# Storing the updated sample SSM states: issuing queue and its hand-off to the expert weight loads

A Trainium2 kernel in raw Bass, reviewed for correctness before it was run.

## The reference

~~~python
import math
import jax, jax.numpy as jnp
from jax import lax
import numpy as np
D_MODEL = 1024
BATCH = 1
SEQ = 256
DEPTH = 1
DEC_BATCH = 8
DEC_SEQ = 4
PAST_LEN = 1024
PAGE_SIZE = 128
SSD_HEADS = 16
SSD_HEAD_DIM = 64
SSD_INNER = SSD_HEADS * SSD_HEAD_DIM
SSD_GROUPS = 2
SSD_STATE = 128
SSD_CONV = 4
SSD_CHUNK = 128
CONV_DIM = SSD_INNER + 2 * SSD_GROUPS * SSD_STATE
ATT_HEADS = 8
ATT_HEAD_DIM = 64
ATT_WIDTH = ATT_HEADS * ATT_HEAD_DIM
DILATED_PATTERNS = ((128, 1), (512, 4), (2048, 16))
MAX_WINDOW = 2048
ATT_BLOCK = 128
MIX_WIDTH = SSD_INNER + ATT_WIDTH
IN_WIDTH = SSD_INNER + CONV_DIM + SSD_HEADS + 3 * ATT_WIDTH
N_EXPERTS = 32
TOP_K = 4
D_EXPERT = D_MODEL
SWIGLU_LIMIT = 7.0
SWIGLU_ALPHA = 1.702
MOE_BLOCK = 128
NORM_EPS = 1e-5
kernel_name = 'hymba_ssd_dilated_swa_moe_step'
def rmsnorm(x, g):
    xf = x.astype(jnp.float32)
    y = xf * lax.rsqrt(jnp.mean(xf * xf, axis=-1, keepdims=True) + NORM_EPS)
    return (y * g.astype(jnp.float32)).astype(x.dtype)
def alibi_slopes():
    return jnp.exp2(-8.0 * jnp.arange(1, ATT_HEADS + 1, dtype=jnp.float32) / ATT_HEADS)
def split_in(u):
    o = 0
    parts = []
    for w in (SSD_INNER, CONV_DIM, SSD_HEADS, ATT_WIDTH, ATT_WIDTH, ATT_WIDTH):
        parts.append(u[..., o:o + w])
        o += w
    return parts
def causal_dwconv(xp, w, b):
    L = xp.shape[1] - (SSD_CONV - 1)
    out = b
    for j in range(SSD_CONV):
        out = out + xp[:, j:j + L] * w[j]
    return out
def segsum(a):
    T = a.shape[-1]
    ab = jnp.broadcast_to(a[..., :, None], a.shape + (T,))
    strict = jnp.tril(jnp.ones((T, T), bool), -1)
    cs = jnp.cumsum(jnp.where(strict, ab, 0.0), axis=-2)
    return jnp.where(jnp.tril(jnp.ones((T, T), bool)), cs, -jnp.inf)
def ssd_chunked(xh, dt, A, Bg, Cg, init_state, chunk):
    b, L, H, P = xh.shape
    G, N = Bg.shape[2], Bg.shape[3]
    E = H // G
    c = L // chunk
    X = (xh * dt[..., None]).reshape(b, c, chunk, G, E, P)
    dA = (dt * A).reshape(b, c, chunk, G, E).transpose(0, 1, 3, 4, 2)
    Bc = Bg.reshape(b, c, chunk, G, N)
    Cc = Cg.reshape(b, c, chunk, G, N)
    cs = jnp.cumsum(dA, axis=-1)
    Lmat = jnp.exp(segsum(dA))
    CB = jnp.einsum('bclgn,bcsgn->bcgls', Cc, Bc)
    y_diag = jnp.einsum('bcgels,bcsgep->bclgep', CB[:, :, :, None] * Lmat, X)
    decay_states = jnp.exp(cs[..., -1:] - cs).transpose(0, 1, 4, 2, 3)
    states = jnp.einsum('bclgn,bclgep->bcgepn', Bc, X * decay_states[..., None])
    states = jnp.concatenate([init_state.reshape(b, G, E, P, N)[:, None], states], axis=1)
    tot = jnp.pad(cs[..., -1].transpose(0, 2, 3, 1), ((0, 0), (0, 0), (0, 0), (1, 0)))
    decay_chunk = jnp.exp(segsum(tot))
    new_states = jnp.einsum('bgezc,bcgepn->bzgepn', decay_chunk, states)
    prev_states, final = new_states[:, :-1], new_states[:, -1]
    y_off = jnp.einsum('bclgn,bcgepn->bclgep', Cc, prev_states) * jnp.exp(cs).transpose(0, 1, 4, 2, 3)[..., None]
    y = (y_diag + y_off).reshape(b, L, H, P)
    return y, final.reshape(b, H, P, N)
def ssd_branch(z, xbc_act, dt_raw, init_state, dt_bias, a_log, d_skip, ssd_norm):
    b, L, _ = xbc_act.shape
    f32 = jnp.float32
    gn = SSD_GROUPS * SSD_STATE
    xh = xbc_act[..., :SSD_INNER].reshape(b, L, SSD_HEADS, SSD_HEAD_DIM).astype(f32)
    Bg = xbc_act[..., SSD_INNER:SSD_INNER + gn].reshape(b, L, SSD_GROUPS, SSD_STATE).astype(f32)
    Cg = xbc_act[..., SSD_INNER + gn:].reshape(b, L, SSD_GROUPS, SSD_STATE).astype(f32)
    dt = jax.nn.softplus(dt_raw.astype(f32) + dt_bias.astype(f32))
    A = -jnp.exp(a_log.astype(f32))
    chunk = SSD_CHUNK if L % SSD_CHUNK == 0 else L
    y, final = ssd_chunked(xh, dt, A, Bg, Cg, init_state.astype(f32), chunk)
    y = y + d_skip.astype(f32)[:, None] * xh
    y = y.reshape(b, L, SSD_INNER) * jax.nn.silu(z.astype(f32))
    yg = y.reshape(b, L, SSD_GROUPS, SSD_INNER // SSD_GROUPS)
    yg = yg * lax.rsqrt(jnp.mean(yg * yg, axis=-1, keepdims=True) + NORM_EPS)
    return yg.reshape(b, L, SSD_INNER) * ssd_norm.astype(f32), final
def merge_by_denominator(outs, lses):
    w = jax.nn.softmax(jnp.stack(lses, 0), axis=0)
    return jnp.einsum('pblh,pblhe->blhe', w, jnp.stack(outs, 0))
def dilated_attn_prompt(q, k, v, slopes):
    b, S, H, e = q.shape
    scale = ATT_HEAD_DIM ** -0.5
    outs, lses = [], []
    for window, dil in DILATED_PATTERNS:
        span = window // dil
        sc = S // dil
        nb = -(-sc // ATT_BLOCK)
        pad = nb * ATT_BLOCK - sc
        def to_blocks(t):
            t = t.reshape(b, sc, dil, H, e).transpose(0, 2, 1, 3, 4)
            t = jnp.pad(t, ((0, 0), (0, 0), (0, pad), (0, 0), (0, 0)))
            return t.reshape(b, dil, nb, ATT_BLOCK, H, e)
        def with_prev(t):
            prev = jnp.pad(t[:, :, :-1], ((0, 0), (0, 0), (1, 0), (0, 0), (0, 0), (0, 0)))
            return jnp.concatenate([prev, t], axis=3)
        qb = to_blocks(q)
        kk = with_prev(to_blocks(k))
        vv = with_prev(to_blocks(v))
        s = jnp.einsum('brnqhe,brnkhe->brnhqk', qb, kk) * scale
        qi = jnp.arange(ATT_BLOCK)[:, None] + ATT_BLOCK
        kj = jnp.arange(2 * ATT_BLOCK)[None, :]
        delta = qi - kj
        blk = jnp.arange(nb)[:, None, None]
        valid = (delta >= 0) & (delta <= span) & (blk * ATT_BLOCK + kj - ATT_BLOCK >= 0)
        bias = -slopes[:, None, None] * (dil * delta).astype(jnp.float32)[None]
        s = jnp.where(valid[:, None], s + bias, -jnp.inf)
        lse = jax.nn.logsumexp(s, axis=-1)
        o = jnp.einsum('brnhqk,brnkhe->brnqhe', jnp.exp(s - lse[..., None]), vv)
        o = o.reshape(b, dil, nb * ATT_BLOCK, H, e)[:, :, :sc].transpose(0, 2, 1, 3, 4).reshape(b, S, H, e)
        lse = lse.transpose(0, 1, 2, 4, 3).reshape(b, dil, nb * ATT_BLOCK, H)[:, :, :sc]
        lse = lse.transpose(0, 2, 1, 3).reshape(b, S, H)
        outs.append(o)
        lses.append(lse)
    return merge_by_denominator(outs, lses)
def dilated_attn_decode(q, k_all, v_all, slopes):
    T = q.shape[1]
    M = k_all.shape[1] - T
    scale = ATT_HEAD_DIM ** -0.5
    outs, lses = [], []
    for window, dil in DILATED_PATTERNS:
        steps = jnp.arange(window // dil + 1)
        idx = M + jnp.arange(T)[:, None] - dil * steps[None, :]
        valid = idx >= 0
        idx_c = jnp.maximum(idx, 0)
        kg = k_all[:, idx_c]
        vg = v_all[:, idx_c]
        s = jnp.einsum('bthe,btkhe->bthk', q, kg) * scale
        bias = -slopes[:, None] * (dil * steps).astype(jnp.float32)[None, :]
        s = jnp.where(valid[:, None, :], s + bias, -jnp.inf)
        lse = jax.nn.logsumexp(s, axis=-1)
        outs.append(jnp.einsum('bthk,btkhe->bthe', jnp.exp(s - lse[..., None]), vg))
        lses.append(lse)
    return merge_by_denominator(outs, lses)
def token_mixer(hn, conv_prev, ssm_prev, win_k_prev, win_v_prev, slopes,
                w_in, conv_w, conv_b, dt_bias, a_log, d_skip, ssd_norm, att_norm, w_out):
    b, L, _ = hn.shape
    f32 = jnp.float32
    z, xbc, dt_raw, q, k, v = split_in(hn @ w_in)
    xbc_ext = jnp.concatenate([conv_prev.astype(xbc.dtype), xbc], axis=1)
    new_conv = xbc_ext[:, -(SSD_CONV - 1):]
    xbc_act = jax.nn.silu(causal_dwconv(xbc_ext, conv_w, conv_b))
    y_ssd, new_ssm = ssd_branch(z, xbc_act, dt_raw, ssm_prev, dt_bias, a_log, d_skip, ssd_norm)
    q = q.reshape(b, L, ATT_HEADS, ATT_HEAD_DIM).astype(f32)
    k = k.reshape(b, L, ATT_HEADS, ATT_HEAD_DIM).astype(f32)
    v = v.reshape(b, L, ATT_HEADS, ATT_HEAD_DIM).astype(f32)
    if win_k_prev is None:
        o = dilated_attn_prompt(q, k, v, slopes)
        keep = min(MAX_WINDOW, L)
        new_k, new_v = k[:, L - keep:], v[:, L - keep:]
    else:
        k_all = jnp.concatenate([win_k_prev.astype(f32), k], axis=1)
        v_all = jnp.concatenate([win_v_prev.astype(f32), v], axis=1)
        o = dilated_attn_decode(q, k_all, v_all, slopes)
        new_k, new_v = k, v
    o = rmsnorm(o.reshape(b, L, ATT_WIDTH), att_norm)
    y = jnp.concatenate([y_ssd, o], axis=-1) @ w_out
    return y, new_conv, new_ssm, new_k, new_v
def moe_ffn(xf, router_w, router_b, w1, b1, w2, b2):
    n_tok, d = xf.shape
    logits = (xf @ router_w).astype(jnp.float32) + router_b.astype(jnp.float32)
    top_val, top_idx = lax.top_k(logits, TOP_K)
    gates = jax.nn.softmax(top_val, axis=-1)
    n_asg = n_tok * TOP_K
    e_flat = top_idx.reshape(-1)
    tok_flat = jnp.arange(n_asg, dtype=jnp.int32) // TOP_K
    order = jnp.argsort(e_flat)
    e_sorted = e_flat[order]
    counts = jnp.bincount(e_flat, length=N_EXPERTS)
    padded = (counts + MOE_BLOCK - 1) // MOE_BLOCK * MOE_BLOCK
    pad_end = jnp.cumsum(padded)
    pad_start = pad_end - padded
    start = jnp.cumsum(counts) - counts
    dest = pad_start[e_sorted] + jnp.arange(n_asg, dtype=jnp.int32) - start[e_sorted]
    n_blocks = -(-n_asg // MOE_BLOCK) + N_EXPERTS
    n_slots = n_blocks * MOE_BLOCK
    slot_tok = jnp.full((n_slots,), n_tok, jnp.int32).at[dest].set(tok_flat[order])
    slot_gate = jnp.zeros((n_slots,), jnp.float32).at[dest].set(gates.reshape(-1)[order])
    block_expert = jnp.minimum(
        jnp.searchsorted(pad_end, jnp.arange(n_blocks, dtype=pad_end.dtype) * MOE_BLOCK, side='right'),
        N_EXPERTS - 1)
    x_pad = jnp.concatenate([xf, jnp.zeros((1, d), xf.dtype)], axis=0)
    xs = x_pad[slot_tok].reshape(n_blocks, MOE_BLOCK, d)
    def expert_block(args):
        xb, e = args
        hcat = xb @ w1[e] + b1[e]
        x_glu = jnp.minimum(hcat[:, ::2], SWIGLU_LIMIT)
        x_lin = jnp.clip(hcat[:, 1::2], -SWIGLU_LIMIT, SWIGLU_LIMIT)
        g = x_glu * jax.nn.sigmoid(SWIGLU_ALPHA * x_glu) * (x_lin + 1.0)
        return g @ w2[e] + b2[e]
    ys = lax.map(expert_block, (xs, block_expert))
    ys = ys.reshape(n_slots, d).astype(jnp.float32) * slot_gate[:, None]
    return jnp.zeros((n_tok + 1, d), jnp.float32).at[slot_tok].add(ys)[:n_tok]
def channel_mixer(hn, router_w, router_b, w1, b1, w2, b2):
    b, L, d = hn.shape
    return moe_ffn(hn.reshape(b * L, d), router_w, router_b, w1, b1, w2, b2).reshape(b, L, d)
def setup_inputs(seed: int = 0) -> dict:
    key = jax.random.key(seed)
    ks = jax.random.split(key, 24)
    f32 = jnp.float32
    buf = min(MAX_WINDOW, PAST_LEN)
    def nrm(k, shape, scale):
        return scale * jax.random.normal(k, shape, f32)
    dt0 = jnp.exp(jax.random.uniform(ks[7], (DEPTH, SSD_HEADS), f32, math.log(1e-3), math.log(1e-1)))
    return {
        'x_prompt': nrm(ks[0], (BATCH, SEQ, D_MODEL), 1.0),
        'x_sample': nrm(ks[1], (DEC_BATCH, DEC_SEQ, D_MODEL), 1.0),
        'state_conv': nrm(ks[2], (DEPTH, DEC_BATCH, SSD_CONV - 1, CONV_DIM), 1.0),
        'state_ssm': nrm(ks[3], (DEPTH, DEC_BATCH, SSD_HEADS, SSD_HEAD_DIM, SSD_STATE), 0.5),
        'cache_win_k': nrm(ks[4], (DEPTH, DEC_BATCH, buf, ATT_HEADS, ATT_HEAD_DIM), 1.0),
        'cache_win_v': nrm(ks[5], (DEPTH, DEC_BATCH, buf, ATT_HEADS, ATT_HEAD_DIM), 1.0),
        'norm_mix': 1.0 + nrm(ks[6], (DEPTH, D_MODEL), 0.02),
        'w_in': nrm(ks[8], (DEPTH, D_MODEL, IN_WIDTH), D_MODEL ** -0.5),
        'conv_w': nrm(ks[9], (DEPTH, SSD_CONV, CONV_DIM), SSD_CONV ** -0.5),
        'conv_b': nrm(ks[10], (DEPTH, CONV_DIM), 0.02),
        'dt_bias': dt0 + jnp.log(-jnp.expm1(-dt0)),
        'a_log': jnp.log(jax.random.uniform(ks[11], (DEPTH, SSD_HEADS), f32, 1.0, 16.0)),
        'd_skip': 1.0 + nrm(ks[12], (DEPTH, SSD_HEADS), 0.1),
        'ssd_norm': 1.0 + nrm(ks[13], (DEPTH, SSD_INNER), 0.02),
        'att_norm': 1.0 + nrm(ks[14], (DEPTH, ATT_WIDTH), 0.02),
        'w_out': nrm(ks[15], (DEPTH, MIX_WIDTH, D_MODEL), MIX_WIDTH ** -0.5),
        'norm_ffn': 1.0 + nrm(ks[16], (DEPTH, D_MODEL), 0.02),
        'router_w': nrm(ks[17], (DEPTH, D_MODEL, N_EXPERTS), D_MODEL ** -0.5),
        'router_b': nrm(ks[18], (DEPTH, N_EXPERTS), 0.01),
        'w1': nrm(ks[19], (DEPTH, N_EXPERTS, D_MODEL, 2 * D_EXPERT), D_MODEL ** -0.5),
        'b1': nrm(ks[20], (DEPTH, N_EXPERTS, 2 * D_EXPERT), 0.01),
        'w2': nrm(ks[21], (DEPTH, N_EXPERTS, D_EXPERT, D_MODEL), D_EXPERT ** -0.5),
        'b2': nrm(ks[22], (DEPTH, N_EXPERTS, D_MODEL), 0.01),
        'norm_final': 1.0 + nrm(ks[23], (D_MODEL,), 0.02),
    }
def reference(x_prompt, x_sample, state_conv, state_ssm, cache_win_k, cache_win_v,
              norm_mix, w_in, conv_w, conv_b, dt_bias, a_log, d_skip, ssd_norm, att_norm, w_out,
              norm_ffn, router_w, router_b, w1, b1, w2, b2, norm_final):
    slopes = alibi_slopes()
    hp, hs = x_prompt, x_sample
    bp = x_prompt.shape[0]
    conv_p, ssm_p, k_p, v_p = [], [], [], []
    conv_s, ssm_s, k_s, v_s = [], [], [], []
    for l in range(DEPTH):
        mix_w = (w_in[l], conv_w[l], conv_b[l], dt_bias[l], a_log[l], d_skip[l], ssd_norm[l], att_norm[l], w_out[l])
        ffn_w = (router_w[l], router_b[l], w1[l], b1[l], w2[l], b2[l])
        zero_conv = jnp.zeros((bp, SSD_CONV - 1, CONV_DIM), hp.dtype)
        zero_ssm = jnp.zeros((bp, SSD_HEADS, SSD_HEAD_DIM, SSD_STATE), jnp.float32)
        m, c, s, k, v = token_mixer(rmsnorm(hp, norm_mix[l]), zero_conv, zero_ssm, None, None, slopes, *mix_w)
        hp = hp + m
        hp = hp + channel_mixer(rmsnorm(hp, norm_ffn[l]), *ffn_w)
        conv_p.append(c); ssm_p.append(s); k_p.append(k); v_p.append(v)
        m, c, s, k, v = token_mixer(rmsnorm(hs, norm_mix[l]), state_conv[l], state_ssm[l],
                                    cache_win_k[l], cache_win_v[l], slopes, *mix_w)
        hs = hs + m
        hs = hs + channel_mixer(rmsnorm(hs, norm_ffn[l]), *ffn_w)
        conv_s.append(c); ssm_s.append(s); k_s.append(k); v_s.append(v)
    y_prompt = rmsnorm(hp, norm_final)
    y_sample = rmsnorm(hs, norm_final)
    return (y_prompt, y_sample,
            jnp.stack(conv_p), jnp.stack(ssm_p), jnp.stack(k_p), jnp.stack(v_p),
            jnp.stack(conv_s), jnp.stack(ssm_s), jnp.stack(k_s), jnp.stack(v_s))
_drawn_inputs = setup_inputs
def setup_inputs(seed=0):
    import zlib
    import numpy as np
    out = dict(_drawn_inputs(seed))
    spreads = {}
    factors = {'b1': 8.0, 'b2': 8.0, 'norm_final': 2.903}
    for name, (base, spread) in spreads.items():
        noise = np.random.default_rng([zlib.crc32(name.encode()), seed]).standard_normal(out[name].shape)
        drawn = base * np.exp(spread * noise) if base else spread * noise
        out[name] = __import__('jax').numpy.asarray(drawn.astype(out[name].dtype))
    for name, factor in factors.items():
        out[name] = (out[name] * factor).astype(out[name].dtype)
    return out
~~~

## The kernel before

This version passed the check below.

Parts that the change does not touch are left out, as marked.

~~~python
from contextlib import ExitStack
import numpy as np
import concourse.bass as bass
from concourse import mybir
F32 = mybir.dt.float32
BF16 = mybir.dt.bfloat16
I32 = mybir.dt.int32
U32 = mybir.dt.uint32
ALU = mybir.AluOpType
ACT = mybir.ActivationFunctionType
AX_X = mybir.AxisListType.X
P = 128
D = 1024
KT = D // P
SEQ = 256
DB, DT = 8, 4
NS = DB * DT
TOK = SEQ + NS
ROWS = [P, P, NS]
PAST = 1024
H, HP, N = 16, 64, 128
SSD = H * HP
G = 2
CONV = 4
CD = SSD + 2 * G * N
CT = CD // P
AH, AE = 8, 64
AW = AH * AE
MIX = SSD + AW
IN_W = SSD + CD + H + 3 * AW
NE, TOPK = 32, 4
PAIRS = NE // 2
F2 = 2 * D
LIMIT, ALPHA, EPS = 7.0, 1.702, 1e-5
PATTERNS = ((128, 1), (512, 4), (2048, 16))
NEG = -1e30
C = 64
MAX_PASS = -(-TOK // C)
SLOT = 2048
RING = 12
MIX_RING = 5
MIX_BASE = RING - MIX_RING
W1_ROWS = 2
W2_ROWS = 4
UNITS = 8
PER_EXPERT = 6
TURN = 4
# ... lines 48 to 51 left out
TILES = ([("q", i, Q0 + i * P) for i in range(4)] + [("k", i, K0 + i * P) for i in range(4)]
         + [("v", i, V0 + i * P) for i in range(4)] + [("x", i, X0 + i * P) for i in range(CT)]
         + [("z", i, Z0 + i * P) for i in range(8)])
NT = len(TILES)
NAT = [n for n, (kind, i, _) in enumerate(TILES) if kind in "kvz" or (kind == "x" and i < 10)]
XP = 3 + SEQ + DB * (3 + DT)
XS0 = 3 + SEQ
XC = XP - 3
def shape_constants():
# ... lines 61 to 75 left out
    put("slot", np.tile(r % C + 1, (P, 1)))
# ... lines 77 to 81 left out
    put("expert", np.tile(np.arange(NE), (P, 1)))
    put("expert_row", (r[:, None] % NE) == (np.arange(NE + 2) % NE)[None, :])
    put("thresholds", np.tile(C * np.arange(1, MAX_PASS), (P, 1)))
# ... lines 85 to 87 left out
    put("seq_cols", np.tile(((s[None, :] // DT) == np.arange(DB)[:, None]).reshape(1, -1), (P, 1)))
# ... lines 89 to 113 left out
CONSTS, CONST_AT, BIAS_OLD, BIAS_PROMPT = shape_constants()
# ... lines 115 to 195 left out
STEPS = mixer_steps()
NAT_ON_DVE = [i for i in range(len(NAT)) if i < 8 and i % 2 == 0]
NAT_ON_ACT = [i for i in range(len(NAT)) if i not in NAT_ON_DVE]
# ... lines 199 to 205 left out
ITEMS = ring_items()
LAST_W_OUT = MIX // P // 2 - 1
TILE_ORDER = (0, 2, 1)
CHUNK_ORDER = (2, 0, 1)
CHUNK_TURN = {c: i + 1 for i, c in enumerate(CHUNK_ORDER)}
BATCHES = [(2, 0)] + [(c, hb) for c in range(2) for hb in range(4)]
ROUNDS = [(g, half, pair) for half in range(2) for g in range(G) for pair in range(2)]
ITEM_AT = {item: n for n, item in enumerate(ITEMS)}
def hymba_step(nc, a, o):
    ctx = ExitStack()
    with ctx:
        sems = {}
        def sem(name):
            if name not in sems:
                sems[name] = ctx.enter_context(nc.semaphore(name))
            return sems[name]
        ring = ctx.enter_context(nc.sbuf_tensor("ring", [P, RING * SLOT], F32))
        WORDS = 28500
        own = ctx.enter_context(nc.sbuf_tensor("own", [P, WORDS], F32))
        ps = ctx.enter_context(nc.psum_tensor("ps", [P, 8, 512], F32))
# ... lines 226 to 302 left out
        conv_o = r_kn[0:59, :]
        state = work[:, 0:DB * 8 * N].rearrange("p (b g j n) -> p b g j n", b=DB, g=G, j=4)
        w0 = DB * 8 * N
        stT = [work[:, w0 + 3 * i * SSD:w0 + (3 * i + 1) * SSD] for i in range(2)]
# ... lines 307 to 317 left out
        GM = [sub(r_v, SSD, 2 * P)] * 2 + [rows_small[:, 0:G * NS]]
# ... lines 319 to 334 left out
        S2 = d3(sub(r_xbcP, 384, 3 * 2 * C), 2 * C)
        sel = d3(sub(r_xbcP, 768, C).bitcast(BF16), C)
        GT = sub(r_xbcP, 832, TOK)
        gT = sub(r_xbcP, 1120, 512)
        ysb = sub(r_xbcP, 1632, D)
        rt = sub(r_xbcP, 2656, 892)
        xg, xl, sg, gg = (sub(r_xbcT, i * 512, 512) for i in range(4))
        nfin = sub(r_xbcT, 2048, D)
        b1p = sub(r_Bcw, 0, F2 // 2).bitcast(BF16)
        b1s = sub(r_xn, 0, F2)
        b1_mid = sub(r_xn, F2, F2 // 2).bitcast(BF16)
        posm = d3(sub(rt, 0, 3 * (NE + 2)), NE + 2)
        gate = d3(sub(rt, 102, 3 * (NE + 2)), NE + 2)
        mask = d3(sub(rt, 204, 96), 32)
        logit = d3(sub(rt, 300, 96), 32)
        top8 = d3(sub(rt, 396, 24), 8)
        idx8 = d3(sub(rt, 420, 24), 8)
        idxf = d3(sub(rt, 444, 24), 8)
        e4 = d3(sub(rt, 468, 12), TOPK)
        rs1 = sub(rt, 480, 3)
        passes = sub(rt, 484, 8)
        passes_i = rt[0:1, 492:493].bitcast(I32)
        more_i = rt[0:1, 493:494].bitcast(I32)
        eq = sub(rt, 500, 3 * TOPK * NE).rearrange("p (i j e) -> p i j e", i=3, j=TOPK)
        def le(c):
            return const("le") if c < 2 else const("le_s", NS)
        def gt(c):
            return const("gt") if c < 2 else const("gt_s", NS)
        def same(c):
            return const("ones") if c < 2 else const("same_s", NS)
        def cols(c):
            return slice(P * c, P * c + ROWS[c])
        def stat2(hd, which):
            return st4[:, 8 * which + hd:8 * which + hd + 1]
        block = ctx.enter_context(nc.Block())
        def slot(n):
            return ring[:, n * SLOT:(n + 1) * SLOT]
        def mix_used(eng, n):
            kind, i = ITEMS[n][0], ITEMS[n][1]
            if kind == "w_in":
                eng.wait_ge(sem("w_used"), i // 2 + 1)
            elif kind == "k":
                eng.wait_ge(sem("k_used"), 2 * i + ITEMS[n][2] + 1)
            else:
                eng.wait_ge(sem("v_used"), i + 1)
        def mix_slot(item):
            return MIX_BASE + ITEM_AT[item] % MIX_RING
        def mix_full(eng, item):
            eng.wait_ge(sem(f"slot_full{mix_slot(item)}"), 16 * (ITEM_AT[item] // MIX_RING + 1))
        MIX_LOADS = [len([item for item in ITEMS if mix_slot(item) == s]) for s in range(RING)]
        def w_out_slot(i):
            return MIX_BASE - 1 if i == LAST_W_OUT else mix_slot(("w_out", i))
        UNIT_SLOTS = (0, 2, None, 4, None, 6, 8, 10)
        def unit(u):
            s = UNIT_SLOTS[u]
            return spare[u // 2 - 1] if s is None else ring[:, s * SLOT:(s + 2) * SLOT]
        def unit_full(u):
            s = UNIT_SLOTS[u]
            return sem("spare_full%d" % (u // 2 - 1)) if s is None else sem(f"slot_full{s}")
        def unit_of(e, j):
            return (PER_EXPERT * e + j) % UNITS
        def unit_base(u):
            return 0 if UNIT_SLOTS[u] is None else moe_base(UNIT_SLOTS[u])
        def moe_base(s):
            if s == w_out_slot(LAST_W_OUT):
                return 16
            return 16 * MIX_LOADS[s]
        MIX_TURNS = [(0, 0, 0), (0, 1, 3), (0, 2, 0), (2, 0, 1), (1, 0, 0), (1, 1, 1), (1, 2, 0)]
        MIX_ON_ACT = [t for t in MIX_TURNS if t[1] == 1]
        MIX_ON_DVE = [t for t in MIX_TURNS if t[1] != 1]
        def wait_mixT(eng, c, q):
            turn = [t for t in MIX_TURNS if t[:2] == (c, q)][0]
            if turn in MIX_ON_ACT:
                eng.wait_ge(sem("mixT_act"), MIX_ON_ACT.index(turn) + 1)
            else:
                eng.wait_ge(sem("mixT_dve"), MIX_ON_DVE.index(turn) + 1)
        def h_bank(c, half):
            return 6 if c == 2 else 2 + 2 * c + half
        LOGIT_BANK = {0: 2, 2: 1, 1: 2}
        PREFIX_BANK = {0: 3, 2: 0, 1: 3}
        XT_BANK = {(0, 0): 2, (0, 1): 3, (2, 0): 0, (1, 0): 4, (1, 1): 5}
        HEAD_SELECTIONS = 5
        FINAL_BANKS = (slice(6, 8), slice(1, 3), slice(3, 6, 2))
        def wait_proj_out(eng, n):
            if n % 2 == 0:
                eng.wait_ge(sem("proj_out_act"), n // 2 + 1)
            else:
                eng.wait_ge(sem("proj_out_dve"), n // 2 + 1)
        def wait_nat_out(eng, i):
            if i in NAT_ON_DVE:
                eng.wait_ge(sem("nat_out_dve"), NAT_ON_DVE.index(i) + 1)
            else:
                eng.wait_ge(sem("nat_out_act"), NAT_ON_ACT.index(i) + 1)
        UT = [n for n in NAT if TILES[n][0] in "vz"]
        zeroed = sem("zeroed")
        @block.sync
        def _(sp):
            sp.dma_start(h[:, 0:2, :], a["x_prompt"][0].rearrange("(i p) d -> p i d", p=P)).then_inc(sem("x_in"), 16)
            sp.dma_start(h[0:NS, 2, :], a["x_sample"].rearrange("b t d -> (b t) d")).then_inc(sem("x_in"), 16)
            sp.dma_start(consts[:, 2 * P:], a["consts"][:, 2 * P:]).then_inc(sem("const_in"), 16)
            w_in = a["w_in"][0].rearrange("(k p) c -> p k c", p=P)
            w_out = a["w_out"][0].rearrange("(k p) c -> p k c", p=P)
            for n, item in enumerate(ITEMS):
                s = mix_slot(item)
                if n == MIX_RING:
                    sp.dma_start(w_dt, a["w_in"][0].rearrange("(k p) c -> p k c", p=P)[:, :, DT0:DT0 + H]).then_inc(sem("small_w_in"), 16)
                    sp.dma_start(w_router, a["router_w"][0].rearrange("(k p) c -> p k c", p=P)).then_inc(sem("small_w_in"), 16)
                    for row in range(W1_ROWS):
                        sp.dma_start(rows_small[32 + (KT // W1_ROWS) * row:32 + (KT // W1_ROWS) * (row + 1), 0:P],
                                     a["norm_ffn"][0].rearrange("(s p o) -> o s p", p=P, o=W1_ROWS)[row], allow_slow_non_contiguous=True).then_inc(sem("small_w_in"), 16)
                if item == ("v", 12):
                    sp.wait_ge(sem("conv_o"), 3)
                    sp.dma_start(o["conv_prompt"], conv_o[0:3]).then_inc(sem("conv_out"), 16)
                    for q in range(DB):
                        sp.dma_start(o["conv_sample"][q], conv_o[7 * q + 7:7 * q + 10, :]).then_inc(sem("conv_out"), 16)
                if item == ("w_out", 0):
                    sp.wait_ge(sem("conv_out"), 16 * (DB + 1))
                    for b in range(DB):
                        if b == 6:
                            sp.wait_ge(sem("go_ps"), 2)
                        sp.dma_start(state[:, b].rearrange("p g j n -> p g (j n)"),
                                     a["state_ssm"][0, b].rearrange("h p n -> (h p) n").rearrange("(g p j) n -> p g (j n)", g=G, j=4)).then_inc(sem("states_in"), 16)
                if n >= MIX_RING:
                    mix_used(sp, n - MIX_RING)
                if item[0] == "w_in":
                    c0 = TILES[item[1]][2]
                    dst, src = d3(slot(s), 2 * P), w_in[:, :, c0:c0 + 2 * P]
                elif item[0] == "w_out":
                    dst, src = d3(slot(s), D), w_out[:, 2 * item[1]:2 * item[1] + 2, :]
                elif item[0] == "k":
                    dst, src = slot(s), a["cache_win_k"][0, item[1]].rearrange("(p k) h e -> p (k h e)", k=8)[:, SLOT * item[2]:SLOT * item[2] + SLOT]
                else:
                    grp, t = item[1] // 8, item[1] % 8
                    dst, src = d3(slot(s), AW), a["cache_win_v"][0, 4 * grp:4 * grp + 4, t * P:t * P + P].rearrange("b p h e -> p b (h e)")
                sp.dma_start(dst, src).then_inc(sem(f"slot_full{s}"), 16)
            sp.wait_ge(sem("M_ready"), len(BATCHES))
            sp.dma_start(d3(slot(w_out_slot(LAST_W_OUT)), D), w_out[:, 2 * LAST_W_OUT:2 * LAST_W_OUT + 2, :]).then_inc(sem(f"slot_full{w_out_slot(LAST_W_OUT)}"), 16)
            def store_states(half):
                sp.wait_ge(sem("state_new"), 16 * half + 16)
                for b in range(4 * half, 4 * half + 4):
                    sp.dma_start(o["ssm_sample"][b].rearrange("h p n -> (h p) n").rearrange("(g p j) n -> p g (j n)", g=G, j=4),
                                 state[:, b].rearrange("p g j n -> p g (j n)")).then_inc(sem("ssm_s_out"), 16)
            w1 = a["w1"][0].rearrange("e (s p o) c -> e s p (o c)", p=P, o=W1_ROWS)
            w2 = a["w2"][0].rearrange("e (s p o) c -> e s p (o c)", p=P, o=W2_ROWS)
            def unit_load(e, r, j):
                u = unit_of(r, j)
                src = w1[bass.ds(e, 1), j] if j < KT // W1_ROWS else w2[bass.ds(e, 1), j - KT // W1_ROWS]
                sp.dma_start(unit(u), src.rearrange("e p c -> p (e c)")).then_inc(unit_full(u), 16)
            def turn_loads(e, before):
                for r in range(TURN):
                    for j in range(PER_EXPERT):
                        sp.wait_ge(sem("expert_slot_used"), before + 2 * (PER_EXPERT * r + j) - 2)
                        unit_load(e + r, r, j)
            sp.wait_ge(sem("yd_ps"), len(BATCHES))
            for part in range(3):
                sp.dma_start(b1s[NE * part:NE * part + NE, :], a["b1"][0]).then_inc(sem("b1_rows_in"), 16)
            for n in [3, 0, 4, 2, 1] + list(range(5, PER_EXPERT * TURN)):
                e, j = n // PER_EXPERT, n % PER_EXPERT
                if n == 0:
                    store_states(0)
                    sp.wait_ge(sem("ssm_s_out"), 16 * 4)
                elif n == 2:
                    sp.wait_ge(sem("y_sums"), 9)
                    sp.wait_ge(sem("fin_out"), 16)
                elif n == 1:
                    store_states(1)
                    sp.wait_ge(sem("ssm_s_out"), 16 * 8)
                elif n == 4:
                    sp.wait_ge(sem("mixT_ps"), len(MIX_TURNS))
                elif n > 4:
                    sp.wait_ge(sem("expert_slot_used"), 2 * n - 2)
                unit_load(e, e, j)
            with sp.Fori(1, NE // TURN) as q:
                turn_loads(q * TURN, q * (2 * PER_EXPERT * TURN))
            sp.wait_ge(sem("passes_ready"), 1)
            npass = sp.value_load(passes_i, min_val=1, max_val=MAX_PASS)
            with sp.If(npass > 1):
                with sp.Fori(1, npass) as p:
                    with sp.Fori(0, NE // TURN) as q:
                        turn_loads(q * TURN, (p * (NE // TURN) + q) * (2 * PER_EXPERT * TURN))
            y_prompt = o["y_prompt"].rearrange("(i p) d -> i p d", p=P)
            for i in range(2):
                sp.wait_ge(sem("y_final"), i + 1)
                sp.dma_start(y_prompt[i], h[:, i, :]).then_inc(sem("y_out"), 16)
            sp.wait_ge(sem("y_final"), 3)
            sp.dma_start(o["y_sample"], h[0:NS, 2, :]).then_inc(sem("y_out"), 16)
            sp.wait_ge(sem("y_out"), 48)
        @block.gpsimd
        def _(pool):
            nc.gpsimd.memset(xbcP[:, :, 0:3], 0.0).then_inc(zeroed, 1)
            nc.gpsimd.memset(dts, 0.0).then_inc(zeroed, 1)
            nc.gpsimd.memset(stat[:, 60:61], EPS)
            nc.gpsimd.memset(stat[:, 0:24], 1.0).then_inc(zeroed, 1)
            pool.wait_ge(sem("ident_in"), 16)
            nc.gpsimd.tensor_copy(four_times.rearrange("p m (q c) -> p m q c", q=4), d3(ident, 32).unsqueeze(2).broadcast_to([P, 4, 4, 32])).then_inc(zeroed, 1)
            for name, src, i0 in (("k", k_nat, 0), ("v", v, 4)):
                for i in range(i0, i0 + 4):
                    wait_nat_out(pool, i)
                pool.dma_start(o[name + "_prompt"].rearrange("(i p) h e -> p i (h e)", p=P), src[:, 0:2, :]).then_inc(sem("kv_out"), 16)
                pool.dma_start(o[name + "_sample"].rearrange("t h e -> t (h e)"), src[0:NS, 2, :]).then_inc(sem("kv_out"), 16)
            dA = dts[:, 48:96]
            dt = dts[:, 0:48]
            pool.wait_ge(sem("dt_ready"), 1)
            pool.wait_ge(sem("conv_out_ps"), 3)
            for i in range(8, 18):
                wait_nat_out(pool, i)
            for c in range(3):
                n = ROWS[c]
                x3 = d3(xs[0:n, c, :], HP)
                nc.gpsimd.tensor_tensor(d3(y[0:n, c, :], HP), x3, bvec[0:n, 32:48].unsqueeze(2).broadcast_to([n, H, HP]),
                                        ALU.mult).then_inc(sem("X_ready"), 1)
                pool.wait_ge(sem("X_ready"), 2 * c + 1)
                nc.gpsimd.tensor_tensor(x3, x3, dt[0:n, 16 * c:16 * c + 16].unsqueeze(2).broadcast_to([n, H, HP]),
                                        ALU.mult).then_inc(sem("X_ready"), 1)
            pool.wait_ge(sem("kv_out"), 64)
            def decays_in(batch):
                c, hb = BATCHES[batch]
                n = ROWS[c]
                heads = H if c == 2 else 4
                if batch >= 3:
                    pool.wait_ge(sem("seg_ps"), batch - 1)
                nc.gpsimd.tensor_tensor(
                    d3(leA[batch % 2] if batch else leA_s, n)[0:n], le(c)[:, 0:n].unsqueeze(1).broadcast_to([n, heads, n]),
                    dA[0:n, 16 * c + heads * hb:16 * c + heads * hb + heads].unsqueeze(2).broadcast_to([n, heads, n]),
                    ALU.mult).then_inc(sem("leA_ready"), 1)
            def decayed_x(c):
                pool.wait_ge(sem("X_ready"), 2 * c + 2)
                pool.wait_ge(sem("ex_ready"), CHUNK_TURN[c])
                nc.gpsimd.tensor_tensor(d3(Xd[c], HP), d3(xs[:, c, :], HP), ex[c][:, 0:16].unsqueeze(2).broadcast_to([P, H, HP]),
                                        ALU.mult).then_inc(sem("Xd_ready"), 1)
            pool.wait_ge(sem("w_used"), NT // 2)
            decays_in(0)
            nc.gpsimd.tensor_copy(d3(dAx[0:NS], 16), dA[0:NS, 32:48].unsqueeze(2).broadcast_to([NS, H, 16])).then_inc(sem("dAx_ready"), 1)
            pool.wait_ge(sem("silu_ready"), CT)
            pool.wait_ge(sem("pv_ps"), 2)
            for g in range(G):
                nc.gpsimd.tensor_tensor(d3(CTm[g], NS), xbcT[:, 10 + g, SEQ:TOK].unsqueeze(1).broadcast_to([P, DB, NS]),
                                        d3(const("seq_cols"), NS), ALU.mult).then_inc(sem("CTm_ready"), 1)
            pool.wait_ge(sem("pav_ps"), 2)
            decays_in(1)
            decays_in(2)
            decayed_x(0)
            decays_in(3)
            pool.wait_ge(sem("Xd_ready"), 1)
            pool.wait_ge(sem("leA_ready"), 4)
            for r in range(1, 4):
                last = nc.gpsimd.tensor_copy(Bn[NS * r:NS * r + NS, 2, :], Bn[0:NS, 2, :])
            last.then_inc(sem("Bn_ready"), 1)
            pool.wait_ge(sem("Bn_ready"), 1)
            decays_in(4)
            def sample_keys(g):
                nc.gpsimd.tensor_tensor(Bm[:, g], Bn[:, 2, g * N:(g + 1) * N].unsqueeze(1).broadcast_to([P, DB, N]),
                                        const("seq_of").unsqueeze(2).broadcast_to([P, DB, N]), ALU.mult).then_inc(sem("Bm_ready"), 1)
            pool.wait_ge(sem("decayed_act"), 1)
            pool.wait_ge(sem("seg_ps"), 1)
            sample_keys(0)
            decays_in(5)
            sample_keys(1)
            decays_in(6)
            decayed_x(1)
            decays_in(7)
            decays_in(8)
            pool.wait_ge(sem("z_ready"), CHUNK_TURN[2])
            pool.wait_ge(sem("yd_out"), 2)
            pool.wait_ge(sem("mix_ready"), 2)
            pool.wait_ge(sem("leA_ready"), 9)
            nc.gpsimd.tensor_tensor(y[0:NS, 2, :], y[0:NS, 2, :], z[0:NS, 2, :], ALU.mult).then_inc(sem("yz_ready"), 1)
            b1_parts = sem("b1_parts")
            pool.wait_ge(b1_parts, 1)
            pool.wait_ge(sem("state_new"), 17)
            nc.gpsimd.tensor_tensor(b1s[0:96], b1s[0:96], b1p[0:96], ALU.subtract).then_inc(b1_parts, 1)
            pool.wait_ge(b1_parts, 3)
            nc.gpsimd.tensor_tensor(b1s[64:96], b1s[64:96], b1_mid[64:96], ALU.subtract).then_inc(b1_parts, 1)
            pool.wait_ge(b1_parts, 4)
            pool.wait_ge(sem("mixT_ps"), 4)
            nc.gpsimd.memset(rt, 0.0).then_inc(zeroed, 1)
            pool.wait_ge(sem("mixT_ps"), len(MIX_TURNS))
            nc.gpsimd.memset(GT, 0.0).then_inc(sem("moe_free"), 1)
            nc.gpsimd.memset(ysb, 0.0).then_inc(sem("ysb_ready"), 1)
            pool.wait_ge(sem("ysb_ready"), 1)
            pool.dma_start(ysb[0:NE, :], a["b2"][0]).then_inc(sem("b1_in"), 16)
            pool.wait_ge(sem("b1_in"), 16)
            pool.wait_ge(sem("expert_slot_used"), RING)
            pool.dma_start(nfin, a["norm_final"].partition_broadcast(P)).then_inc(sem("b1_in"), 16)
            pool.wait_ge(sem("kv_out"), 64)
            pool.wait_ge(sem("conv_out"), 16 * (DB + 1))
            pool.wait_ge(sem("fin_out"), 16)
            pool.wait_ge(sem("ssm_s_out"), 16 * 8)
        @block.scalar
        def _(act):
            def square_sums(i):
                n = ROWS[i]
                nc.scalar.activation(xn[0:n, i, :], h[0:n, i, :], ACT.Square, scale=D ** -0.5, accum_out=stat[0:n, i:i + 1]).then_inc(sem("ss_ready"), 1)
            def norm_rows(call):
                act.wait_ge(sem("ss_ready"), 3 * call + 3)
                nc.scalar.activation(stat[:, 16:19], stat[:, 0:3], ACT.Sqrt, bias=stat[:, 60:61]).then_inc(sem("rt_ready"), 1)
            def norm_tile(c, s):
                n = ROWS[c]
                act.wait_ge(sem("h_mixed"), (2, 5, 3)[c])
                square_sums(c)
                act.wait_ge(sem("ss_ready"), s + 4)
                nc.scalar.activation(stat[0:n, 16 + c:17 + c], stat[0:n, c:c + 1], ACT.Sqrt, bias=stat[0:n, 60:61]).then_inc(sem("rt_ready"), 1)
            def normed_tile(c, s):
                n = ROWS[c]
                act.wait_ge(sem("rstd_ready"), s + 2)
                nc.scalar.activation(xn[0:n, c, :], h[0:n, c, :], ACT.Copy, scale=stat[0:n, 20 + c:21 + c]).then_inc(sem("xn_ready"), 1)
            def gate_exp(c, s):
                n = ROWS[c]
                act.wait_ge(sem("mask_ready"), s + 1)
                nc.scalar.activation(e4[0:n, c], e4[0:n, c], ACT.Exp, accum_out=rs1[0:n, c:c + 1]).then_inc(sem("exp_ready"), 1)
            act.dma_start(consts[:, 0:2 * P], a["consts"][:, 0:2 * P]).then_inc(sem("ident_in"), 16)
            act.dma_start(rows_small[0:8, 0:P], a["norm_mix"][0].rearrange("(k p) -> k p", p=P)).then_inc(sem("vec_in"), 16)
            act.dma_start(rows_small[8:16, 0:P], a["norm_ffn"][0].rearrange("(k p) -> k p", p=P)).then_inc(sem("vec_in"), 16)
            act.dma_start(rows_small[16:24, 0:P], a["ssd_norm"][0].rearrange("(k p) -> k p", p=P)).then_inc(sem("vec_in"), 16)
            act.dma_start(rows_small[24:28, 0:P], a["att_norm"][0].rearrange("(k p) -> k p", p=P)).then_inc(sem("vec_in"), 16)
            for i, name in enumerate(("dt_bias", "a_log", "d_skip")):
                act.dma_start(rows_small[0:1, P + 16 * i:P + 16 * i + 16], a[name]).then_inc(sem("vec_in"), 16)
            act.dma_start(rows_small[0:1, P + 48:P + 80], a["router_b"]).then_inc(sem("vec_in"), 16)
            act.dma_start(rows29[0:24, :], a["state_conv"][0].rearrange("b t c -> (b t) c")).then_inc(sem("rows_in"), 16)
            act.dma_start(rows29[24:28, :], a["conv_w"][0]).then_inc(sem("rows_in"), 16)
            act.dma_start(rows29[28:29, :], a["conv_b"]).then_inc(sem("rows_in"), 16)
            act.wait_ge(zeroed, 3)
            nc.scalar.activation(stat[:, 61:62], stat[:, 60:61], ACT.Sqrt)
            act.wait_ge(sem("x_in"), 32)
            square_sums(0)
            square_sums(2)
            norm_rows(0)
            for k in range(4):
                act.wait_ge(sem("xnT_ps"), k + 1)
                nc.scalar.activation(xnT[:, k, :], ps[:, k, 0:TOK], ACT.Copy).then_inc(sem("xnT_act"), 1)
            act.dma_start(bias_o, a["bias_old"]).then_inc(sem("att_bias_in"), 16)
            act.dma_start(bias_p, a["bias_prompt"].rearrange("p (h k) -> p h k", h=AH)).then_inc(sem("att_bias_in"), 16)
            act.wait_ge(sem("vecs_ready"), 2)
            nc.scalar.activation(bvec[:, 16:32], bvec[:, 16:32], ACT.Exp).then_inc(sem("ea_ready"), 1)
            sums = [0]
            def row_sums(rows, column):
                if sums[0]:
                    act.wait_ge(sem("y_sums"), sums[0])
                sums[0] += 1
                n = rows.shape[0]
                nc.scalar.activation(squares[0:n], rows, ACT.Square, scale=512 ** -0.5, accum_out=stat[0:n, column:column + 1]).then_inc(sem("y_sums"), 1)
            def chunk_sums(c, turn):
                act.wait_ge(sem("yz_ready"), turn)
                for g in range(G):
                    row_sums(y[0:ROWS[c], c, 512 * g:512 * g + 512], 2 * c + g)
            def chunk_decays(c):
                n = ROWS[c]
                act.wait_ge(sem("cs_ready"), CHUNK_TURN[c])
                nc.scalar.activation(ex[c][0:n], ex[c][0:n], ACT.Exp).then_inc(sem("ex_ready"), 1)
            def decay_weights(batch):
                c, _ = BATCHES[batch]
                n = ROWS[c]
                act.wait_ge(sem("seg_ps"), batch + 1)
                if batch >= 2:
                    act.wait_ge(sem("M_ready"), batch - 1)
                nc.scalar.activation(Lb[batch % 2][0:n], ps[0:n, 1, :], ACT.Exp).then_inc(sem("L_ready"), 1)
            def state_columns(b):
                act.wait_ge(sem("stT_ps"), 2 * b + 1)
                if b >= 2:
                    act.wait_ge(sem("yo_s_ps"), b - 1)
                nc.scalar.activation(stT[b % 2][:, 0:512], ps[:, 2, :], ACT.Copy).then_inc(sem("stT_act"), 1)
            def gate_silu(c):
                n = ROWS[c]
                nc.scalar.activation(z[0:n, c], z[0:n, c], ACT.Silu).then_inc(sem("z_ready"), 1)
            for kind, i in STEPS:
                if kind == "proj" and i % 2 == 0:
                    what, j, _ = TILES[i]
                    act.wait_ge(sem("proj_ps"), i // 2 + 1)
                    src = ps[:, i % 2, 0:TOK]
                    if what == "q":
                        nc.scalar.activation(qT[:, j, :], src, ACT.Copy, scale=AE ** -0.5).then_inc(sem("proj_out_act"), 1)
                    elif what == "k":
                        nc.scalar.activation(kT[:, j, :], src, ACT.Copy).then_inc(sem("proj_out_act"), 1)
                    elif what == "x":
                        nc.scalar.activation(xbcP[:, j, 3:XS0], src[:, 0:SEQ], ACT.Copy)
                        nc.scalar.activation(d3(xbcP[:, j, XS0:XP], 7)[:, :, 3:7], d3(src[:, SEQ:TOK], DT), ACT.Copy).then_inc(sem("proj_out_act"), 1)
                    else:
                        u = UT.index(i)
                        if u >= 3:
                            act.wait_ge(sem("nat_ps"), NAT.index(UT[u - 3]) + 1)
                        nc.scalar.activation(utmp[:, u % 3, :], src, ACT.Copy).then_inc(sem("proj_out_act"), 1)
                elif kind == "silu":
                    act.wait_ge(sem("conv_ready"), i + 1)
                    src = conv_t[:, i % 2, :]
                    nc.scalar.activation(xbcT[:, i, 0:SEQ], src[:, 0:SEQ], ACT.Silu)
                    nc.scalar.activation(d3(xbcT[:, i, SEQ:TOK], DT), d3(src[:, SEQ:XC], 7)[:, :, 3:7], ACT.Silu).then_inc(sem("silu_ready"), 1)
                elif kind == "nat" and i in NAT_ON_ACT:
                    what, j, _ = TILES[NAT[i]]
                    act.wait_ge(sem("nat_ps"), i + 1)
                    dst, j = {"k": (k_nat, j), "v": (v, j), "z": (z, j), "x": (xs, j)}[what]
                    if what == "x" and j >= 8:
                        dst, j = Bn, j - 8
                    if what == "z" and j == 0:
                        act.wait_ge(sem("score_ps"), DB)
                    nc.scalar.activation(dst[:, 0:2, j * P:(j + 1) * P], d3(ps[:, 2, 0:2 * P], P), ACT.Copy)
                    nc.scalar.activation(dst[0:NS, 2, j * P:(j + 1) * P], ps[0:NS, 2, 2 * P:3 * P], ACT.Copy).then_inc(sem("nat_out_act"), 1)
                elif kind == "exp":
                    act.wait_ge(sem("negmax_ready"), i // 4 + 1)
                    nc.scalar.activation(Pb[:, i, :], Pb[:, i, :], ACT.Exp, bias=neg_max[:, i:i + 1], accum_out=row_sum[:, i:i + 1]).then_inc(sem("score_exp"), 1)
                elif kind == "ptrans":
                    act.wait_ge(sem("ptrans_ps"), i + 1)
                    bank = 6 + i % 2
                    for half in range(2):
                        nc.scalar.activation(Pb[:, i, P * half:P * half + P].rearrange("p (q j c) -> p j q c", q=4, j=4),
                                             ps[:, bank, P * half:P * half + P].rearrange("p (j q c) -> p j q c", j=4, q=4), ACT.Copy)
                    nc.scalar.activation(d3(Pb[0:NS, i, 2 * P:2 * P + 32], 8), d3(ps[0:NS, bank, 2 * P:3 * P], 32)[:, :, 0:8], ACT.Copy).then_inc(sem("PT_ready"), 1)
                elif kind == "dt":
                    act.wait_ge(sem("dt_ps"), 1)
                    act.wait_ge(sem("score_ps"), DB)
# ... lines 744 to 878 left out
        def _(dve):
# ... lines 880 to 1084 left out
            def weights(batch):
# ... lines 1086 to 1090 left out
                if c == 2:
                    M, L = (t[0:n].rearrange("p (g h t) -> p g h t", g=G, h=8) for t in (Mb[0], Lb[0]))
                    gm = d3(GM[2], n)[0:n].unsqueeze(2).broadcast_to([n, G, 8, n])
                else:
                    M, L = d3(Mb[batch % 2], P), d3(Lb[batch % 2], P)
# ... lines 1096 to 1121 left out
            def new_states(turn):
# ... lines 1123 to 1125 left out
                for b in range(4 * half, 4 * half + 4):
                    old = state[:, b, g, 2 * pair:2 * pair + 2]
                    nc.vector.scalar_tensor_tensor(old, old, edx[:, 8 * g + b:8 * g + b + 1], ps[:, 4:6, N * (b % 4):N * (b % 4) + N],
                                                   ALU.mult, ALU.add).then_inc(sem("state_new"), 1)
            def add_carried():
                dve.wait_ge(sem("yo_ps"), 2)
# ... lines 1132 to 1373 left out
        def _(pe):
# ... lines 1375 to 1413 left out
            def old_state(b):
                for g in range(G):
                    if b:
                        pe.wait_ge(sem(("stT_act", "stT_dve")[g]), b)
                    for j in range(4):
                        last = nc.tensor.transpose(ps[:, 2 + g, j * P:(j + 1) * P], state[:, b, g, j, :], ident)
                    last.then_inc(sem("stT_ps"), 1)
            turn = [None, 0]
# ... lines 1422 to 1643 left out
            def new_states(turn):
                g, half, pair = ROUNDS[turn]
                if turn:
                    pe.wait_ge(sem("state_new"), 4 * turn)
                else:
                    pe.wait_ge(sem("Xs_ready"), 1)
# ... lines 1650 to 1794 left out
            wait_mixT(pe, 1, 2)
            pe.wait_ge(sem("state_new"), 4 * len(ROUNDS))
            def first_router():
                pe.wait_ge(sem("small_w_in"), 32)
# ... lines 1799 to 1948 left out
INPUTS = ["x_prompt", "x_sample", "state_conv", "state_ssm", "cache_win_k", "cache_win_v", "norm_mix", "w_in", "conv_w", "conv_b",
          "dt_bias", "a_log", "d_skip", "ssd_norm", "att_norm", "w_out", "norm_ffn", "router_w", "router_b", "w1", "b1", "w2", "b2", "norm_final"]
OUTPUTS = [("y_prompt", (SEQ, D), (1, SEQ, D)), ("y_sample", (NS, D), (DB, DT, D)),
           ("conv_prompt", (3, CD), (1, 1, 3, CD)), ("ssm_prompt", (H, HP, N), (1, 1, H, HP, N)),
           ("k_prompt", (SEQ, AH, AE), (1, 1, SEQ, AH, AE)), ("v_prompt", (SEQ, AH, AE), (1, 1, SEQ, AH, AE)),
           ("conv_sample", (DB, 3, CD), (1, DB, 3, CD)), ("ssm_sample", (DB, H, HP, N), (1, DB, H, HP, N)),
           ("k_sample", (NS, AH, AE), (1, DB, DT, AH, AE)), ("v_sample", (NS, AH, AE), (1, DB, DT, AH, AE))]
def kernel(**inputs):
# ... lines 1957 to 1961 left out
    a = {n: nc.dram_tensor("in_" + n, v.shape, mybir.dt.from_np(v.dtype), kind="ExternalInput").ap() for n, v in arrays.items()}
    o = {n: nc.dram_tensor("out_" + n, shape, F32, kind="ExternalOutput").ap() for n, shape, _ in OUTPUTS}
# ... lines 1964 to 1967 left out
~~~

## The change

The eight stores of the updated sample SSM states move from the sync engine's queue to the GpSimd queue. In the loop over `n` the sync engine then only issues expert weight loads, and it waits on `ssm_s_out` before it loads over the ring slots that held the states. GpSimd issues the first four stores once half 0 of the states is updated, and the other four after the first subtraction of the `b1` split. This starts the second half's stores earlier and keeps them out of the weight load order.

~~~diff
--- before.py
+++ after.py
@@ -468,13 +468,8 @@
                     dst, src = d3(slot(s), AW), a["cache_win_v"][0, 4 * grp:4 * grp + 4, t * P:t * P + P].rearrange("b p h e -> p b (h e)")
                 sp.dma_start(dst, src).then_inc(sem(f"slot_full{s}"), 16)
             sp.wait_ge(sem("M_ready"), len(BATCHES))
             sp.dma_start(d3(slot(w_out_slot(LAST_W_OUT)), D), w_out[:, 2 * LAST_W_OUT:2 * LAST_W_OUT + 2, :]).then_inc(sem(f"slot_full{w_out_slot(LAST_W_OUT)}"), 16)
-            def store_states(half):
-                sp.wait_ge(sem("state_new"), 16 * half + 16)
-                for b in range(4 * half, 4 * half + 4):
-                    sp.dma_start(o["ssm_sample"][b].rearrange("h p n -> (h p) n").rearrange("(g p j) n -> p g (j n)", g=G, j=4),
-                                 state[:, b].rearrange("p g j n -> p g (j n)")).then_inc(sem("ssm_s_out"), 16)
             w1 = a["w1"][0].rearrange("e (s p o) c -> e s p (o c)", p=P, o=W1_ROWS)
             w2 = a["w2"][0].rearrange("e (s p o) c -> e s p (o c)", p=P, o=W2_ROWS)
             def unit_load(e, r, j):
                 u = unit_of(r, j)
@@ -490,15 +485,13 @@
                 sp.dma_start(b1s[NE * part:NE * part + NE, :], a["b1"][0]).then_inc(sem("b1_rows_in"), 16)
             for n in [3, 0, 4, 2, 1] + list(range(5, PER_EXPERT * TURN)):
                 e, j = n // PER_EXPERT, n % PER_EXPERT
                 if n == 0:
-                    store_states(0)
                     sp.wait_ge(sem("ssm_s_out"), 16 * 4)
                 elif n == 2:
                     sp.wait_ge(sem("y_sums"), 9)
                     sp.wait_ge(sem("fin_out"), 16)
                 elif n == 1:
-                    store_states(1)
                     sp.wait_ge(sem("ssm_s_out"), 16 * 8)
                 elif n == 4:
                     sp.wait_ge(sem("mixT_ps"), len(MIX_TURNS))
                 elif n > 4:
@@ -599,11 +592,18 @@
             pool.wait_ge(sem("mix_ready"), 2)
             pool.wait_ge(sem("leA_ready"), 9)
             nc.gpsimd.tensor_tensor(y[0:NS, 2, :], y[0:NS, 2, :], z[0:NS, 2, :], ALU.mult).then_inc(sem("yz_ready"), 1)
             b1_parts = sem("b1_parts")
+            def store_states(half):
+                pool.wait_ge(sem("state_new"), 16 * half + 16)
+                for b in range(4 * half, 4 * half + 4):
+                    pool.dma_start(o["ssm_sample"][b].rearrange("h p n -> (h p) n").rearrange("(g p j) n -> p g (j n)", g=G, j=4),
+                                   state[:, b].rearrange("p g j n -> p g (j n)")).then_inc(sem("ssm_s_out"), 16)
+            store_states(0)
             pool.wait_ge(b1_parts, 1)
             pool.wait_ge(sem("state_new"), 17)
             nc.gpsimd.tensor_tensor(b1s[0:96], b1s[0:96], b1p[0:96], ALU.subtract).then_inc(b1_parts, 1)
+            store_states(1)
             pool.wait_ge(b1_parts, 3)
             nc.gpsimd.tensor_tensor(b1s[64:96], b1s[64:96], b1_mid[64:96], ALU.subtract).then_inc(b1_parts, 1)
             pool.wait_ge(b1_parts, 4)
             pool.wait_ge(sem("mixT_ps"), 4)
~~~

## The check

The check is the build for the chip, then a run in the instruction-level simulator with its race detector on. The run must end, and the outputs must be finite and agree with the reference within bounds. The ways it can end:

A. it passes
B. a data race: two accesses to the same memory (SBUF, PSUM or DRAM) that nothing orders, a PSUM bank conflict among them
C. a semaphore race: a wait that different increments can meet, or an increment or clear that is not ordered with a wait and can change what the wait sees
D. deadlock or hang: instructions wait on each other for ever, whether the build finds the cycle, the simulator stops, or the run times out
E. NaN or inf turns up in an output or on the way
F. wrong values: finite, but they differ from the reference by more than the check allows
G. a read of memory that was never written or still holds another tile's data, or an access out of bounds
H. the build refuses the kernel: no space, an operand or instruction that the hardware rules do not allow, or a check of the builder such as low-precision accumulation
I. the chip stops the program with an error

## The review, before the run

**Memory shared by the states and the weights.** If `work` starts at the ring's first word, as the waits imply, `state` covers `DB * 8 * N` = 8192 words, which is slots 0 to 3. Samples 0–3 lie under unit 0 (slots 0, 1) and samples 4–7 under unit 1 (slots 2, 3). The load `n == 0` must follow the first four stores, and `n == 1` must follow all eight. The only guards are `sp.wait_ge(sem("ssm_s_out"), 16 * 4)` and `16 * 8`.

**Counts on `ssm_s_out`.** Eight stores add 16 each, so 128 in total. The wait for 128, and the one at the end of the GpSimd block, can be met only by all eight.

The wait for 64 is different. Before the change, the sync engine issued four stores, waited for 64, and issued the other four only later, at `n == 1`. At the first wait only the first four increments could exist.

Now GpSimd runs `store_states(0)`, waits for `b1_parts` 1 and `state_new` 17, subtracts, then runs `store_states(1)` after `state_new` 32. Nothing on GpSimd waits on `ssm_s_out` between the two halves.

**Does something else order the halves?** `state_new` 17 to 32 come from DVE's `new_states` for turns 4–7. PE's `new_states` shows only `state_new` 4 * turn after the first turn. `b1_parts` 1 should follow from the `b1_rows_in` loads, which are issued before the sync engine's wait. No visible step needs unit 0's load or the sync engine passing 64. The second four stores can therefore be in flight while the sync engine still waits for 64.

**Does one queue help?** The Trainium skill's page "DMA: Bandwidth & Descriptors" says that DMAs through one queue may finish their writes out of order. It also says that two transfers sharing a semaphore can fill each other's count. Three stores of samples 0–3 plus one of samples 4–7 also make 64. The sync engine could then load `w1` over a state still being read out. Each store moves 512 KiB and competes with the 2 MiB load of unit 3, while half 1 is only sixteen DVE instructions of 256 elements per partition. An overlap is plausible.

Elsewhere the code avoids partial counts. `act.wait_ge(sem("x_in"), 32)` waits for both loads although `square_sums(0)` needs one. GpSimd waits for `b1_in` 16 before issuing its next load on that semaphore. `small_w_in` 32 out of 64 on PE is the one visible exception, and PE may already be ordered after all four loads there.

**Deadlock.** The sync engine now depends on GpSimd reaching `store_states(0)`. The earlier GpSimd waits (`z_ready`, `yd_out`, `mix_ready`, `leA_ready`) belong to the mixer, whose weights are all issued before that point. `store_states(1)` delays the second subtraction until `state_new` 32. This would hang only if an omitted DVE or PE step before that count depends, directly or through another engine, on `b1_parts` 4 or on other GpSimd work behind `store_states(1)`. PE waits for `state_new` 32 before the first router, so the later `rt` memset should not feed back.

**Checked and safe.**
- DVE writes of `state` against the store reads: `state_new` 16 and 32 on GpSimd cover each half, since DVE increments in order and half 0 takes turns 0–3.
- Shapes, access patterns and dtypes of the stores are unchanged. They are plain FP32 copies, legal from GpSimd.
- `b1_parts` keeps its order of increments, and `state_new` 17 is still waited for.
- The final GpSimd wait for 128 closes the output.
- Numerics are untouched.

**Least trusted place:** `sp.wait_ge(sem("ssm_s_out"), 16 * 4)` against the unsequenced second call, `store_states(1)`.

Chances: A 15%, B 8%, C 67%, D 7%, E 0%, F 1%, G 1%, H 1%, I 0%.

Forecast: C

## The result

The version failed with a semaphore race.

~~~text
SemaphoreRace: Pool (I-774) increments semaphore 121:ssm_s_out from 64 to 80 and is not ordered after SP (I-188)'s wait for it >= 64, which can be met by Pool (I-766) (incremented it to 16), Pool (I-767) (incremented it to 32), Pool (I-768) (incremented it to 48), Pool (I-769) (incremented it to 64) and also by Pool (I-767) (incremented it to 32), Pool (I-768) (incremented it to 48), Pool (I-769) (incremented it to 64) and this update: on hardware the wait may pass after either.
~~~

## The repair

A later version passed the same check. Against the failing version:

~~~diff
--- before.py
+++ after.py
@@ -485,19 +485,19 @@
                 sp.dma_start(b1s[NE * part:NE * part + NE, :], a["b1"][0]).then_inc(sem("b1_rows_in"), 16)
             for n in [3, 0, 4, 2, 1] + list(range(5, PER_EXPERT * TURN)):
                 e, j = n // PER_EXPERT, n % PER_EXPERT
                 if n == 0:
                     sp.wait_ge(sem("ssm_s_out"), 16 * 4)
                 elif n == 2:
                     sp.wait_ge(sem("y_sums"), 9)
                     sp.wait_ge(sem("fin_out"), 16)
                 elif n == 1:
-                    sp.wait_ge(sem("ssm_s_out"), 16 * 8)
+                    sp.wait_ge(sem("ssm_s_last"), 16 * 4)
                 elif n == 4:
                     sp.wait_ge(sem("mixT_ps"), len(MIX_TURNS))
                 elif n > 4:
                     sp.wait_ge(sem("expert_slot_used"), 2 * n - 2)
                 unit_load(e, e, j)
             with sp.Fori(1, NE // TURN) as q:
                 turn_loads(q * TURN, q * (2 * PER_EXPERT * TURN))
             sp.wait_ge(sem("passes_ready"), 1)
             npass = sp.value_load(passes_i, min_val=1, max_val=MAX_PASS)
@@ -589,21 +589,22 @@
             decays_in(8)
             pool.wait_ge(sem("z_ready"), CHUNK_TURN[2])
             pool.wait_ge(sem("yd_out"), 2)
             pool.wait_ge(sem("mix_ready"), 2)
             pool.wait_ge(sem("leA_ready"), 9)
             nc.gpsimd.tensor_tensor(y[0:NS, 2, :], y[0:NS, 2, :], z[0:NS, 2, :], ALU.mult).then_inc(sem("yz_ready"), 1)
             b1_parts = sem("b1_parts")
             def store_states(half):
                 pool.wait_ge(sem("state_new"), 16 * half + 16)
+                done = sem("ssm_s_out" if half == 0 else "ssm_s_last")
                 for b in range(4 * half, 4 * half + 4):
                     pool.dma_start(o["ssm_sample"][b].rearrange("h p n -> (h p) n").rearrange("(g p j) n -> p g (j n)", g=G, j=4),
-                                   state[:, b].rearrange("p g j n -> p g (j n)")).then_inc(sem("ssm_s_out"), 16)
+                                   state[:, b].rearrange("p g j n -> p g (j n)")).then_inc(done, 16)
             store_states(0)
             pool.wait_ge(b1_parts, 1)
             pool.wait_ge(sem("state_new"), 17)
             nc.gpsimd.tensor_tensor(b1s[0:96], b1s[0:96], b1p[0:96], ALU.subtract).then_inc(b1_parts, 1)
             store_states(1)
             pool.wait_ge(b1_parts, 3)
             nc.gpsimd.tensor_tensor(b1s[64:96], b1s[64:96], b1_mid[64:96], ALU.subtract).then_inc(b1_parts, 1)
             pool.wait_ge(b1_parts, 4)
             pool.wait_ge(sem("mixT_ps"), 4)
@@ -613,19 +614,20 @@
             nc.gpsimd.memset(ysb, 0.0).then_inc(sem("ysb_ready"), 1)
             pool.wait_ge(sem("ysb_ready"), 1)
             pool.dma_start(ysb[0:NE, :], a["b2"][0]).then_inc(sem("b1_in"), 16)
             pool.wait_ge(sem("b1_in"), 16)
             pool.wait_ge(sem("expert_slot_used"), RING)
             pool.dma_start(nfin, a["norm_final"].partition_broadcast(P)).then_inc(sem("b1_in"), 16)
             pool.wait_ge(sem("kv_out"), 64)
             pool.wait_ge(sem("conv_out"), 16 * (DB + 1))
             pool.wait_ge(sem("fin_out"), 16)
-            pool.wait_ge(sem("ssm_s_out"), 16 * 8)
+            pool.wait_ge(sem("ssm_s_out"), 16 * 4)
+            pool.wait_ge(sem("ssm_s_last"), 16 * 4)
         @block.scalar
         def _(act):
             def square_sums(i):
                 n = ROWS[i]
                 nc.scalar.activation(xn[0:n, i, :], h[0:n, i, :], ACT.Square, scale=D ** -0.5, accum_out=stat[0:n, i:i + 1]).then_inc(sem("ss_ready"), 1)
             def norm_rows(call):
                 act.wait_ge(sem("ss_ready"), 3 * call + 3)
                 nc.scalar.activation(stat[:, 16:19], stat[:, 0:3], ACT.Sqrt, bias=stat[:, 60:61]).then_inc(sem("rt_ready"), 1)
             def norm_tile(c, s):
~~~

## Which parts matter

Each of these was run through the same check:

- only the part of the repair at lines 494 to 494 (from `sp.wait_ge(sem("ssm_s_out"), 16 * 8)`) of the failing version: failed with a semaphore race, as before
- only the part of the repair at lines 598 to 600 (from `for b in range(4 * half, 4 * half + 4):`) of the failing version: deadlocked ("DeadlockException: Deadlock detected! / simulate(): machine quiescent with 44 timeline(s) still parked — deadlock: /   core 0 I-1251: parked on SemWait { wait: SyncWait { sync_type: semaphore, id: 212, ant_name: Some("glu_ready"), wait_mode: sem_ge_reg, wait_value: None, wait_reg: Some("Activation_tmp_1248") }, receive_overhead_ns: 8 }")
- only the part of the repair at lines 622 to 622 (from `pool.wait_ge(sem("ssm_s_out"), 16 * 8)`) of the failing version: failed with a semaphore race, as before
- the repair without its part at lines 494 to 494 (from `sp.wait_ge(sem("ssm_s_out"), 16 * 8)`) of the failing version: deadlocked ("DeadlockException: Deadlock detected! / simulate(): machine quiescent with 44 timeline(s) still parked — deadlock: /   core 0 I-1252: parked on SemWait { wait: SyncWait { sync_type: semaphore, id: 212, ant_name: Some("glu_ready"), wait_mode: sem_ge_reg, wait_value: None, wait_reg: Some("Activation_tmp_1249") }, receive_overhead_ns: 8 }")
- the repair without its part at lines 598 to 600 (from `for b in range(4 * half, 4 * half + 4):`) of the failing version: failed with a semaphore race, as before
- the repair without its part at lines 622 to 622 (from `pool.wait_ge(sem("ssm_s_out"), 16 * 8)`) of the failing version: deadlocked ("DeadlockException: Deadlock detected! / simulate(): machine quiescent with 5 timeline(s) still parked — deadlock: /   core 0 I-4573: parked on SemWait { wait: SyncWait { sync_type: semaphore, id: 121, ant_name: Some("ssm_s_out"), wait_mode: sem_ge_imm, wait_value: Some(128), wait_reg: None }, receive_overhead_ns: 8 }")

## Why

**The fault.** The stores of both halves increment one semaphore in `.then_inc(sem("ssm_s_out"), 16)`, while the sync engine waits for a partial count before the load `n == 0`: `sp.wait_ge(sem("ssm_s_out"), 16 * 4)`. A count of 64 names the stores of samples 0–3 only if no later store can have incremented by then.

Before the change this held by program order. The sync engine issued four stores, waited for 64, and issued the other four only at `n == 1`, after the loads for `n` 0, 4 and 2. After the change GpSimd issues all eight. Between the halves it waits for `b1_parts` 1, `state_new` 17 and `state_new` 32, with one subtraction. None of these follows from the sync engine passing its wait, and GpSimd does not wait on `ssm_s_out` there.

**The message.** I-766 to I-769 raise the semaphore to 16, 32, 48 and 64, so they are the four stores of `store_states(0)`. I-774 raises it from 64 to 80, so it is the fifth store, the one for `b` = 4. The four numbers between them fit the three waits and the subtraction.

The tool's second set is I-767, I-768, I-769 and I-774, which also sums to 64. It leaves out I-766, the store for `b` = 0. The wait may then pass with that store unfinished.

**The repair.** The cure has two linked parts. `done = sem("ssm_s_out" if half == 0 else "ssm_s_last")` with `.then_inc(done, 16)` gives each half its own semaphore. Each then reaches 64 only when all four of its stores are done. This removes the second set rather than hiding it.

The two changed waits follow from that. At `n == 1` the sync engine waits for `ssm_s_last` 64. Half 0 is already covered, because `n == 0` comes earlier in `[3, 0, 4, 2, 1]`. The closing GpSimd waits take 64 on each semaphore.

**What the part runs show.**
- Either wait changed without the split increments still fails with the semaphore race. So does the repair without lines 598 to 600.
- The split alone, or the repair without line 494, removes the race report and deadlocks. In the sync block the wait for 128 at `n == 1` stands before that load and every later one. In the GpSimd block the four half-0 stores are all that increment `ssm_s_out`, so it stops at 64. The sync engine therefore waits for increments that no instruction makes, and the later weights never load. The printed waiter, on `glu_ready`, is presumably downstream; its code is left out.
- The repair without line 622 deadlocks on `ssm_s_out` with value 128. The remaining wait for 128 is the one that closes the GpSimd block, after all eight stores.

Moving the stores to GpSimd, and placing `store_states(1)` after the first subtraction, are not faults: the repaired version keeps both and passes.

**Not settled.** The definition of `work` is left out, so it is inferred from the waits, not shown, that samples 0–3 lie under unit 0. Whether wrong values would have appeared in a simulated run was not run. A GpSimd wait for `ssm_s_out` 64 before `store_states(1)` should also remove the second set, at the price of holding GpSimd; not run.

## On a chip

It could do harm: the Trainium skill's page "DMA: Bandwidth & Descriptors" says a DMA's 16 engines post their increments separately, and reports stale data on trn2 when two DMAs in flight shared one semaphore. Here a quick engine's increment from sample 4's store could stand in for a slow engine's from samples 0–3, so the `w1` load could overwrite a state still being read and `ssm_sample` would be wrong. This rests on that page and on the inferred overlap of `state` with unit 0; no chip run is shown.

## The review in hindsight

The review named the cause and the right letter. The deciding step was "Nothing on GpSimd waits on `ssm_s_out` between the two halves", followed by a check of whether `b1_parts` or `state_new` could order the halves through another engine. Its arithmetic, "Three stores of samples 0–3 plus one of samples 4–7 also make 64", is the second set in the tool's message.

It also separated the safe count from the unsafe one: 128 needs all eight stores, while 64 is partial. It did not let the shared GpSimd queue stand as an ordering.

Its worry that `store_states(1)` might cause a hang was properly left open, since the relevant DVE and PE lines are left out. The repaired version keeps that placement and passes, which closes it.

## What to carry to other kernels

When DMAs move from the engine that waits on them to another engine, check every wait for a partial count on their semaphore. Program order on the old engine may have been all that kept later increments out, and sharing a queue does not replace it. Give each group that is waited for separately its own semaphore, and change every wait on the old total in the same edit: here the split without either changed wait deadlocked.
